# A change to a kernel

A Trainium2 kernel in Tile for eight cores. Each change is traced through the code before it is run; then its result is given, and at the end why.

## The inputs

From the reference program:

~~~python
D_MODEL = 1024
BATCH = 1
SEQ = 512
DEPTH = 1
D_SC = 512
SC_KERNEL = 3
D_POOL = 512
POOL_WINDOWS = (2, 4, 8, 16)
N_POOL_GROUPS = 4
POOL_GROUP = D_POOL // N_POOL_GROUPS
POOL_OUT_GROUP = D_MODEL // N_POOL_GROUPS
D_CONF = 512
CONF_KERNEL = 31
N_DIFF_HEADS = 4
DIFF_HEAD_DIM = 64
D_DIFF_QK = N_DIFF_HEADS * 2 * DIFF_HEAD_DIM
D_DIFF_V = N_DIFF_HEADS * 2 * DIFF_HEAD_DIM
Q_BLOCK = 128
N_BRANCHES = 4
N_IN = 3 * D_SC + D_POOL + 2 * D_CONF + 2 * D_DIFF_QK + D_DIFF_V + N_BRANCHES * D_MODEL
D_FF = 2816
FFN_KERNEL = 3
EPS = 1e-6
kernel_name = "hybrid_parallel_gated_mixers"
_first_inputs = setup_float32
_narrow_inputs = setup_float32
~~~

The reference program's inputs, by name, type and shape, before any split over the cores:

~~~text
x: bfloat16 [1, 512, 1024]
mix_norm: bfloat16 [1, 1024]
w_in: bfloat16 [1, 1024, 8704]
sc_conv: bfloat16 [1, 3, 512]
sc_out: bfloat16 [1, 512, 1024]
pool_w: bfloat16 [1, 4, 128, 256]
pool_scale: bfloat16 [1, 1024]
conf_conv: bfloat16 [1, 31, 512]
conf_conv_b: bfloat16 [1, 512]
conf_ln_g: bfloat16 [1, 512]
conf_ln_b: bfloat16 [1, 512]
conf_out: bfloat16 [1, 512, 1024]
q_norm: bfloat16 [1, 64]
k_norm: bfloat16 [1, 64]
lambda_q1: bfloat16 [1, 64]
lambda_k1: bfloat16 [1, 64]
lambda_q2: bfloat16 [1, 64]
lambda_k2: bfloat16 [1, 64]
diff_subln: bfloat16 [1, 128]
diff_out: bfloat16 [1, 512, 1024]
w_o: bfloat16 [1, 1024, 1024]
ffn_norm: bfloat16 [1, 1024]
ffn_up: bfloat16 [1, 1024, 5632]
ffn_conv: bfloat16 [1, 3, 5632]
ffn_down: bfloat16 [1, 2816, 1024]
~~~

## The kernel

This version passes the check below.

~~~python
import numpy as np
from concourse import bass, mybir
from concourse.libnrt import ArmIdentity
from concourse.kernels.custom_comms.operand import get_peer_info
BF = mybir.dt.bfloat16
FP16 = mybir.dt.float16
F32 = mybir.dt.float32
ALL = ("core_a", "core_b", "hbm")
Q4 = ("core_a", "core_b")
GROUP = [list(range(8))]
ACT = mybir.ActivationFunctionType
OP = mybir.AluOpType
EPS = 1e-6
NEG = -1e30
HALO = 32
OWN = 256
LOC = HALO + OWN
S = 512
def input_shard_spec():
    return {
        "sc_conv": (None, None, Q4),
        "sc_out": (None, None, Q4),
        "pool_w": (None, Q4, None, None),
        "pool_scale": (None, Q4),
        "conf_conv": (None, None, Q4),
        "conf_conv_b": (None, Q4),
        "conf_ln_g": (None, Q4),
        "conf_ln_b": (None, Q4),
        "conf_out": (None, None, Q4),
        "diff_out": (None, None, Q4),
        "ffn_down": (None, ALL, None),
    }
def _cores():
    return {a.logical: a.pa for a in (ArmIdentity(k, n=128) for k in range(128))}
def _bf16(a):
    import ml_dtypes
    return np.ascontiguousarray(a.astype(ml_dtypes.bfloat16))
def _halo():
    out = np.ones((2, 96, 1), np.float32)
    out[0, 0:HALO] = 0.0
    return out
def _bands():
    out = np.zeros((8, 128, 512), np.float32)
    s = np.arange(128)[:, None]
    t = np.arange(128)[None, :]
    for g, w in enumerate((2, 4, 8, 16)):
        inside = (s <= t) & (s > t - w)
        edge = inside / np.minimum(t + 1, w) - (s == t)
        inner = inside / w - (s == t)
        before = (s - 128 > t - w) / w
        for h in range(2):
            o = out[2 * g + h]
            o[:, 0:128] = inner if h else edge
            o[:, 128:256] = inner
            o[:, 256:384] = before
            if h:
                o[0:HALO, 384:512] = before[128 - HALO:]
    return out
def kernel(tc, ins, outs):
    nc = tc.nc
    pid = nc.partition_id()
    q4 = nc.snap(pid // 2)
    half = nc.snap(pid % 2)
    E = mybir.EngineType
    with tc.sbuf_pool(name="sb", bufs=1) as pool, tc.psum_pool(name="ps", bufs=7) as psum:
        with tc.manual_schedule(engines={E.PE, E.DVE, E.Activation, E.Pool, E.SP}):
            _body(tc, nc, pool, psum, ins, outs, pid, q4, half)
def _body(tc, nc, pool, psum, ins, outs, pid, q4, half):
    def sb(shape, name, dt=BF, tag=None):
        return pool.tile(shape, dt, name=name, tag=tag or name)
    def ps():
        return psum.tile([128, 512], F32, name="ps", tag="ps")
    def psb(dt=BF):
        return psum.tile([128, 1024], dt, name="psb", tag="ps")
    mm, tr = nc.tensor.matmul, nc.tensor.transpose
    V, A, P = nc.vector, nc.scalar, nc.gpsimd
    AX = mybir.AxisListType.X
    I32 = mybir.dt.int32
    ident_d = nc.inline_tensor(_bf16(np.eye(128)), name="ident_c")
    later_d = nc.inline_tensor(np.stack([np.zeros((128, 1), np.float32), np.ones((128, 1), np.float32)]), name="later_c")
    bands_d = nc.inline_tensor(_bf16(_bands()), name="bands_c")
    halo_d = nc.inline_tensor(_halo(), name="halo_c")
    xw = sb([96, 3, 1024], "xw")
    ident = sb([128, 128], "ident")
    hm = sb([96, 1], "hm", F32)
    ones_bf = sb([128, 128], "ones_bf")
    V.memset(ones_bf[:], 1.0)
    ones_row = ones_bf[:].unsqueeze(1).broadcast_to([128, 4, 128])
    junk = sb([128, 1024], "junk")
    xin = ins["x"][0]
    nc.sync.dma_start(out=xw[:, 1, :], in_=xin[bass.ds(half * 256 + 64, 96), :])
    nc.gpsimd.dma_start(out=ident[:], in_=ident_d[:, :])
    nc.scalar.dma_start(out=xw[HALO:96, 0, :], in_=xin[bass.ds(half * 256, 64), :])
    A.activation(junk[:, 0:1], ones_bf[:, 0:1], ACT.Sqrt)
    nc.sync.dma_start(out=xw[0:HALO, 0, :], in_=xin[bass.ds(half * 224, HALO), :])
    nc.scalar.dma_start(out=xw[:, 2, :], in_=xin[bass.ds(half * 256 + 160, 96), :])
    nc.scalar.dma_start(out=hm[:], in_=halo_d[bass.ds(half, 1), :, :].rearrange("o p n -> (o p) n"))
    later = sb([128, 1], "later", F32)
    nc.scalar.dma_start(out=later[:], in_=later_d[bass.ds(half, 1), :, :].rearrange("o p n -> (o p) n"))
    parB = sb([32, 128], "parB")
    V.memset(parB[:], 0.0)
    eps = sb([128, 1], "eps", F32)
    V.memset(eps[:], EPS)
    nhalf = sb([128, 2], "nhalf", F32)
    V.memset(nhalf[:], -0.5)
    qTz = sb([128, 2, 256], "qTz", FP16)
    V.memset(qTz[:], 0.0)
    parA = sb([8, 128], "parA")
    parC = sb([31, 128], "parC")
    parD = sb([10, 128], "parD")
    parK = sb([2, 128], "parK")
    fcv = sb([6, 352], "fcv")
    nc.gpsimd.dma_start(out=parC[:, :], in_=ins["conf_conv"][0])
    nc.gpsimd.dma_start(out=parA[:, :], in_=ins["mix_norm"][0].rearrange("(k p) -> k p", p=128))
    R = {n: i for i, n in enumerate(("conf_conv_b", "conf_ln_g", "conf_ln_b", "diff_subln",
                                     "lambda_q1", "lambda_k1", "lambda_q2", "lambda_k2", "sc_conv"))}
    def prow(eng, n, cols=128, c0=0, rows=1):
        src = ins[n][0] if rows > 1 else ins[n][:, :]
        return eng.dma_start(out=parB[R[n]:R[n] + rows, c0:c0 + cols], in_=src)
    for n in ("conf_conv_b", "lambda_q1", "lambda_k1", "lambda_q2", "lambda_k2"):
        prow(nc.gpsimd, n, 64 if n[0] == "l" else 128)
    chain = []
    def load(out, in_, depth=3):
        d = nc.sync.dma_start(out=out, in_=in_)
        if len(chain) >= depth:
            tc.add_manual_dep(d.ins, chain[-depth].ins.name, mybir.DependencyInfo(mybir.DependencyClass.Sync, mybir.DependencyReason.DATA), reason="pace")
        chain.append(d)
    wz_src = ins["w_in"][0][:, 0:4608].rearrange("(k p) (i q n) -> p k i q n", p=128, i=9, q=4)
    wz = sb([128, 8, 9, 128], "wz")
    slot = {"q": 0, "k": 1, "a": 2, "g": 3, "v": 4, "pool": 5, "b": 6, "c": 7, "x": 8}
    col = {"b": 0, "c": 1, "x": 2, "pool": 3, "a": 4, "g": 5, "q": 6, "k": 7, "v": 8}
    def load_z(n):
        load(out=wz[:, :, slot[n], :], in_=wz_src[:, :, col[n], bass.ds(q4, 1), :], depth=2 if n in "cxb" else 4)
    def wzt(n, k):
        return wz[:, k, slot[n], :]
    masks = sb([128, 896], "masks")
    bands = sb([128, 512], "bands")
    for n in ("q", "k", "g"):
        load_z(n)
    for d in range(2):
        nc.sync.dma_start(out=parK[0:1, 64 * d:64 * d + 64], in_=ins["q_norm"][:, :])
        nc.sync.dma_start(out=parK[1:2, 64 * d:64 * d + 64], in_=ins["k_norm"][:, :])
    for n in ("a", "v", "pool", "c"):
        load_z(n)
    load_z("x")
    load_z("b")
    wg = sb([128, 8, 4, 256], "wg")
    wg_src = ins["w_in"][0][:, 4608:8704].rearrange("(k p) (b q n) -> p k b q n", p=128, b=4, q=4)
    def load_g(b):
        for k in (0, 4):
            load(out=wg[:, k:k + 4, b, :], in_=wg_src[:, k:k + 4, b, bass.ds(q4, 1), :])
    load_g(1)
    nc.sync.dma_start(out=bands[:], in_=bands_d[bass.ds(pid, 1), :, :].rearrange("o p n -> (o p) n"))
    pw = sb([128, 256], "pw")
    nc.sync.dma_start(out=pw[:], in_=ins["pool_w"][0, 0])
    nc.sync.dma_start(out=parD[0:2, :], in_=ins["pool_scale"][0].rearrange("(a p) -> a p", p=128))
    nc.sync.dma_start(out=parD[2:10, :], in_=ins["ffn_norm"][0].rearrange("(k p) -> k p", p=128))
    fc_src = ins["ffn_conv"][0].rearrange("t (g n) -> t g n", g=2)
    wout = {}
    xo = sb([64, 1024], "xo")
    for t, (n, b) in enumerate((("sc_out", 0), ("conf_out", 2), ("diff_out", 3))):
        load_g(b)
        wout[n] = sb([128, 4, 256], n)
        load(out=wout[n][:], in_=ins[n][0].rearrange("(q p) n -> p q n", p=128))
        nc.sync.dma_start(out=fcv[2 * t:2 * t + 2, :], in_=fc_src[t, :, bass.ds(pid * 352, 352)])
    for h in range(2):
        nc.sync.dma_start(out=xo[h * 32:(h + 1) * 32, :], in_=ins["x"][0, bass.ds(pid * 32 + h * 256, 32), :])
    wo = sb([128, 8, 1024], "wo")
    wo_src = ins["w_o"][0].rearrange("(k p) n -> p k n", p=128)
    def load_wo(parts):
        for n, k in parts:
            load(out=wo[:, k:k + 4, n:n + 256], in_=wo_src[:, k:k + 4, n:n + 256], depth=3)
    wo_parts = [(n, k) for n in range(0, 1024, 256) for k in (0, 4)]
    load_wo(wo_parts[:6])
    wup = sb([128, 8, 2, 352], "wup")
    wup_src = ins["ffn_up"][0].rearrange("(k p) (g n) -> p k g n", p=128, g=2)
    FT = [(0, 128), (128, 128), (256, 96)]
    wdn = sb([128, 3, 1024], "wdn")
    def held(d, after):
        tc.add_manual_dep(d.ins, after.ins.name, mybir.DependencyInfo(mybir.DependencyClass.Sync, mybir.DependencyReason.DATA), reason="late")
    def load_wup(parts, after):
        for j, (g, k) in enumerate(parts):
            load(out=wup[:, k:k + 2, g, :], in_=wup_src[:, k:k + 2, g, bass.ds(pid * 352, 352)], depth=4)
            if j == 0 and after is not None:
                held(chain[-1], after)
    def load_wdn(after):
        for i, (o, n) in enumerate(FT):
            load(out=wdn[0:n, i, :], in_=ins["ffn_down"][0, o:o + n, :])
            if i == 0:
                held(chain[-1], after)
    stall = sb([128, 8, 4], "stall", F32)
    h2T = [sb([128, 8, 256], f"h2T{h}") for h in range(2)]
    rball = [sb([128, 256], f"rball{h}") for h in range(2)]
    gat = sb([128, 4, OWN], "gat")
    gsc = sb([128, 4, OWN], "gsc")
    gcf = sb([128, 4, OWN], "gcf")
    mrow = [sb([128, 8, 32], f"mrow{a}") for a in range(2)]
    kT = sb([128, 512], "kT", FP16)
    vpeer = sb([128, 2, 128], "vpeer")
    import contextlib
    es = contextlib.ExitStack()
    cc = es.enter_context(tc.collective(replica_groups=GROUP, shared_outs=[t[:] for t in (stall, gsc, gat, gcf, *mrow, kT, vpeer, *h2T, *rball)], sems=14))
    cores = _cores()
    def to_peer(out, in_, sem):
        for arm in tc.SwitchCoreId([mybir.EngineType.Pool], n=128):
            to = get_peer_info(arm.pa, cores[arm.logical ^ 1])
            cc.remote_dma(out, in_, remote_sem=sem, local_sem=cc.sems[8], pid=to.peer_pid, routing_id=to.peer_routing_id, dma_engine_mask=to.peer_dma_mask)
    def to_row_half(g, sem):
        for arm in tc.SwitchCoreId([mybir.EngineType.Pool], n=128):
            q = arm.logical % 8 // 2
            to = [get_peer_info(arm.pa, cores[arm.logical ^ x]) for x in (2, 4, 6)]
            free, masks_ = 0xFFFF, [0, 0, 0]
            for i, n in ((1, 4), (2, 4), (0, 8)):
                for b in range(16):
                    if n and (to[i].peer_dma_mask & free) >> b & 1:
                        masks_[i] |= 1 << b
                        free &= ~(1 << b)
                        n -= 1
                assert n == 0
            cc.remote_dma_fused([bass.RemoteDMATransfer(dma_engine_mask=m, srcs=[g[:, q, :]], dsts=[bass.Dst(g[:, q, :], rid=t.peer_routing_id, pnc=t.peer_pid, write_sem=sem.sem)])
                                 for t, m in zip(to, masks_)], local_sem=cc.sems[8])
    REP = "R p f -> S p R f"
    def rsqrt_pool(out, ssum, mul, n):
        V.tensor_scalar(out, ssum, mul, EPS, OP.mult, OP.add)
        P.tensor_tensor(out, out, nhalf[0:out.shape[0], 0:n], OP.pow)
    warm = psum.tile([128, 512], F32, name="warm", tag="warm", bufs=1)
    def warm_up(n):
        for _ in range(n):
            mm(warm[:], ones_bf[:], ones_row, start=True, stop=True)
    warm_up(8)
    ident16 = sb([128, 128], "ident16", FP16)
    V.tensor_copy(ident16[:], ident[:])
    ppA = sb([128, 8], "ppA", F32)
    wcol = sb([128, 31], "wcol")
    parps = psb()
    tr(parps[:, 0:31], parC[:, :], ident[0:31, 0:31])
    tr(parps[:, 32:40], parA[:, :], ident[0:8, 0:8])
    warm_up(3)
    dconv = sb([128, 31, 128], "dconv")
    def diag_pool(j0, n):
        P.affine_select(dconv[:, j0:j0 + n, :], wcol[:, j0:j0 + n].unsqueeze(2).broadcast_to([128, n, 128]),
                        pattern=[[0, n], [1, 128]], compare_op=OP.is_equal, fill=0.0, base=0, channel_multiplier=-1)
    ssum = sb([128, 6], "ssum", F32)
    rstd = sb([128, 3], "rstd", F32)
    junk2 = sb([128, 512], "junk2")
    diag = sb([96, 3, 96], "diag", FP16)
    hL = sb([128, 8, LOC], "hL", FP16)
    hps = [ps() for _ in range(7)] + [warm]
    def squares(t):
        A.activation(junk[0:96, 0:512], xw[:, t, 0:512], ACT.Square, scale=1.0 / 32, accum_out=ssum[0:96, t:t + 1])
        V.tensor_tensor_reduce(junk2[0:96, :], xw[:, t, 512:], xw[:, t, 512:], 1.0 / 1024, EPS, OP.mult, OP.add, ssum[0:96, 3 + t:4 + t])
    def root(t):
        A.activation(rstd[0:96, t:t + 1], ssum[0:96, t:t + 1], ACT.Sqrt, bias=ssum[0:96, 3 + t:4 + t])
    def scaled_identity(t):
        V.reciprocal(rstd[0:96, t:t + 1], rstd[0:96, t:t + 1])
        if t == 0:
            V.tensor_scalar(diag[:, t, :], ident[0:96, 0:96], rstd[0:96, t:t + 1], hm[:, 0:1], OP.mult, OP.mult)
        else:
            V.tensor_scalar(diag[:, t, :], ident[0:96, 0:96], rstd[0:96, t:t + 1], None, OP.mult)
    def transpose_own(t):
        for k in range(8):
            mm(hps[k][:, t * 96:(t + 1) * 96], xw[:, t, k * 128:(k + 1) * 128], diag[:, t, :], start=True, stop=True)
    squares(1)
    root(1)
    squares(0)
    V.tensor_copy(wcol[:], parps[:, 0:31])
    V.tensor_copy(ppA[:], parps[:, 32:40])
    scaled_identity(1)
    root(0)
    squares(2)
    scaled_identity(0)
    root(2)
    scaled_identity(2)
    for t in (1, 0, 2):
        transpose_own(t)
        if t == 1:
            for k in range(6):
                mm(hps[k][:, LOC:LOC + 128], ones_bf[:], ones_bf[:], start=True, stop=True)
    P.memset(masks[:, 256:896], 0.0)
    for c in (256, 768):
        P.affine_select(masks[:, c:c + 128], masks[:, c:c + 128], pattern=[[-1, 128]], compare_op=OP.is_ge, fill=-NEG, base=0, channel_multiplier=1)
    diag_pool(0, 16)
    diag_pool(16, 15)
    prow(nc.gpsimd, "sc_conv", rows=3)
    for n in ("diff_subln", "conf_ln_g", "conf_ln_b"):
        prow(nc.gpsimd, n)
    for k in range(8):
        if k % 2 == 0:
            V.tensor_scalar(hL[:, k, :], hps[k][:, 0:LOC], ppA[:, k:k + 1], None, OP.mult)
        else:
            A.activation(hL[:, k, :], hps[k][:, 0:LOC], ACT.Copy, scale=ppA[:, k:k + 1])
    for c in (0, 384):
        V.tensor_scalar(masks[:, c:c + 256], later[:].broadcast_to([128, 256]), NEG, -NEG, OP.mult, OP.add)
    kq = ps()
    for t in range(2):
        for k in range(8):
            mm(kq[:, t * 256:(t + 1) * 256], hL[:, k, HALO + t * 128:HALO + (t + 1) * 128],
               wz[:, k, 0:2, :].rearrange("p a b -> p (a b)"), start=k == 0, stop=k == 7)
    ksq = sb([128, 512], "ksq")
    kss = sb([128, 8], "kss", F32)
    krs = sb([128, 8], "krs", F32)
    A.activation(junk[:, 0:1], ones_bf[:, 0:1], ACT.Tanh)
    A.activation(ksq[:], kq[:], ACT.Square)
    V.tensor_reduce(kss[:], ksq[:].rearrange("p (t d) -> p t d", d=64), AX, OP.add)
    aps, gps = ps(), ps()
    NC_ = OWN + 30
    for k in range(8):
        mm(gps[:, 0:NC_], wzt("g", k), hL[:, k, 2:LOC], start=k == 0, stop=k == 7)
    kgps = psb()
    tr(kgps[:, 0:2], parK[:], ident[0:2, 0:2])
    for k in range(8):
        mm(aps[:, 0:NC_], wzt("a", k), hL[:, k, 2:LOC], start=k == 0, stop=k == 7)
    th = sb([128, NC_], "th")
    A.activation(th[:], gps[:, 0:NC_], ACT.Tanh, scale=0.5)
    xv = sb([128, 8], "nx", F32)
    y = sb([128, 8], "ny", F32)
    t_ = sb([128, 8], "nt", F32)
    kqn = sb([128, 512], "kqn", FP16)
    yg = sb([128, NC_], "yg")
    kgc = sb([128, 2], "kgc", F32)
    kg = sb([128, 1], "kg", F32)
    V.tensor_scalar(xv[:], kss[:], 1.0 / 64, EPS, OP.mult, OP.add)
    V.tensor_scalar(t_[:].bitcast(I32), xv[:].bitcast(I32), 1, None, OP.logical_shift_right)
    V.tensor_scalar(y[:].bitcast(I32), t_[:].bitcast(I32), -1.0, float(0x5F3759DF), OP.mult, OP.add)
    NIT = 3
    for it in range(NIT):
        V.tensor_tensor(t_[:], y[:], y[:], OP.mult)
        V.scalar_tensor_tensor(t_[:], t_[:], -0.5, xv[:], OP.mult, OP.mult)
        V.scalar_tensor_tensor(krs[:] if it == NIT - 1 else y[:], t_[:], 1.5, y[:], OP.add, OP.mult)
        if it == 1:
            V.tensor_copy(kgc[:], kgps[:, 0:2])
    V.tensor_scalar(kg[:], kgc[:, 0:1], kgc[:, 1:2], -0.125, OP.mult, OP.mult)
    V.tensor_tensor(kqn[:].rearrange("p (t d) -> p t d", d=64), kq[:].rearrange("p (t d) -> p t d", d=64),
                    krs[:].unsqueeze(2).broadcast_to([128, 8, 64]), OP.mult)
    V.scalar_tensor_tensor(yg[:], th[:], 1.0, aps[:, 0:NC_], OP.add, OP.mult)
    vz = sb([128, 2, 2, 128], "vz")
    def vz_rows(i):
        v_ = ps()
        for t in range(2):
            for k in range(8):
                mm(v_[:, t * 128:t * 128 + 128], hL[:, k, HALO + t * 128:HALO + (t + 1) * 128], wz[:, k, 4 + i, :], start=k == 0, stop=k == 7)
        A.copy(vz[:, i, :, :], v_[:, 0:256].rearrange("p (t n) -> p t n", t=2))
    vz_rows(0)
    to_peer(vpeer[:], vz[:, 0, :, :], cc.sems[6])
    vz_rows(1)
    ktp = psb(FP16)
    for i in range(4):
        tr(ktp[:, i * 128:(i + 1) * 128], kqn[:, i * 128:(i + 1) * 128], ident16[:])
    cps = ps()
    for j in range(16):
        mm(cps[:, 0:OWN], dconv[:, j, :], yg[:, j:j + OWN], start=j == 0, stop=False)
    ktv = ktp[:, 0:512].rearrange("p (t qk n) -> p t qk n", t=2, qk=2)
    V.tensor_scalar(kT[:, 256:512].rearrange("p (t n) -> p t n", t=2), ktv[:, :, 1, :], kg[:, 0:1], None, OP.mult)
    V.tensor_copy(qTz[0:64, 0, :].rearrange("p (t n) -> p t n", t=2), ktv[0:64, :, 0, :])
    V.tensor_copy(qTz[64:128, 1, :].rearrange("p (t n) -> p t n", t=2), ktv[64:128, :, 0, :])
    to_peer(kT[:, 0:256], kT[:, 256:512], cc.sems[5])
    for j in range(16, 31):
        mm(cps[:, 0:OWN], dconv[:, j, :], yg[:, j:j + OWN], start=False, stop=j == 30)
    pp = sb([128, 32], "pp", F32)
    parps = psb()
    tr(parps[:, 0:32], parB[:], ident[0:32, 0:32])
    V.tensor_copy(pp[:], parps[:, 0:32])
    def par(n, i=0, p=128):
        return pp[0:p, R[n] + i:R[n] + i + 1]
    lp = sb([64, 2], "lp")
    V.tensor_tensor(lp[:, 0:1], par("lambda_q1", p=64), par("lambda_k1", p=64), OP.mult)
    V.tensor_tensor(lp[:, 1:2], par("lambda_q2", p=64), par("lambda_k2", p=64), OP.mult)
    yc2 = sb([128, 2 * OWN], "yc2")
    A.activation(yc2[:, 0:OWN], cps[:, 0:OWN], ACT.Identity, bias=par("conf_conv_b"), scale=0.5)
    A.activation(yc2[:, OWN:], yc2[:, 0:OWN], ACT.Square)
    def own(g):
        return g[:, bass.ds(q4, 1), :].rearrange("p o f -> p (o f)")
    ccps, cxps, cbps = ps(), ps(), ps()
    def sc_mm(p_, n, lo):
        for k in range(8):
            mm(p_[:, 0:LOC - lo], wzt(n, k), hL[:, k, lo:LOC], start=k == 0, stop=k == 7)
    sc_mm(ccps, "c", 30)
    c_sb = sb([128, 258], "c_sb")
    A.copy(c_sb[:], ccps[:, 0:258])
    lps = ps()
    mm(lps[:, 0:2], ones_bf[0:64, 0:128], lp[:], start=True, stop=True)
    le = sb([128, 2], "le", F32)
    A.activation(le[:], lps[:, 0:2], ACT.Exp)
    nlam = sb([128, 1], "nlam", F32)
    V.tensor_scalar(nlam[:], le[:, 1:2], le[:, 0:1], -0.2, OP.subtract, OP.add)
    hzp = ps()
    for k in range(8):
        mm(hzp[0:HALO, 0:128], hL[:, k, 0:HALO], wzt("pool", k), start=k == 0, stop=k == 7)
    zph = sb([HALO, 128], "zph")
    A.copy(zph[:], hzp[0:HALO, 0:128])
    stp = lps
    for i in range(4):
        mm(stp[:, 4 + i:5 + i], yc2[:, i * 128:(i + 1) * 128], ones_bf[:, 0:1], start=True, stop=True)
    st = sb([128, 4], "st", F32)
    V.tensor_copy(st[:], stp[:, 4:8])
    cc.wait_inc(cc.sems[5], 16, acquire=[kT[:, 0:256]])
    cc.remote_dma_broadcast_einops(stall[:], st[:], local_sem=cc.sems[8], remote_sem=cc.sems[0], repeat=REP)
    sc_mm(cxps, "x", 30)
    tiles = ((0, 384), (1, 512))
    rl = sb([128, 4], "rl", F32)
    lsum = sb([128, 4], "lsum", F32)
    nmx = sb([128, 4], "nmx", F32)
    p_t = []
    for t, nk in tiles:
        for m in range(2):
            i = t * 2 + m
            sps = ps()
            mm(sps[:, 0:nk], qTz[:, m, t * 128:(t + 1) * 128], kT[:, 0:nk], start=True, stop=True)
            ns = sb([128, nk], f"ns{i}", F32)
            V.tensor_tensor_reduce(ns[:], masks[:, t * 384:t * 384 + nk], sps[:, 0:nk], 1.0, 3.0e38, OP.add, OP.min, nmx[:, i:i + 1])
            p = sb([128, nk], f"p{i}")
            A.activation(p[:], ns[:], ACT.Exp, bias=nmx[:, i:i + 1], scale=-1.0, accum_out=lsum[:, i:i + 1])
            p_t.append(p)
    a_sb = []
    def softmax_out(t, nk):
        V.reciprocal(rl[:, 2 * t:2 * t + 2], lsum[:, 2 * t:2 * t + 2])
        a1 = sb([128, nk], f"a1{t}")
        V.tensor_scalar(a1[:], p_t[2 * t][:], rl[:, 2 * t:2 * t + 1], None, OP.mult)
        a2 = sb([128, nk], f"a2{t}")
        V.tensor_scalar(a2[:], p_t[2 * t + 1][:], rl[:, 2 * t + 1:2 * t + 2], nlam[:, 0:1], OP.mult, OP.mult)
        a = sb([128, nk], f"a{t}")
        V.tensor_tensor(a[:], a1[:], a2[:], OP.add)
        a_sb.append(a)
    softmax_out(*tiles[0])
    softmax_out(*tiles[1])
    cc.wait_inc(cc.sems[6], 16, acquire=[vpeer[:]])
    cc.wait_inc(cc.sems[0], 16, acquire=[stall[:]])
    sc_mm(cbps, "b", 32)
    tot = sb([128, 4], "tot", F32)
    V.tensor_reduce(tot[:], stall[:].rearrange("p (q h) f -> p h f q", h=2)[:, bass.ds(half, 1), :, :], AX, OP.add)
    mv = sb([128, 6], "mv", F32)
    V.tensor_scalar(mv[:, 0:2], tot[:, 0:2], 1.0 / 512, None, OP.mult)
    V.tensor_tensor(mv[:, 2:4], mv[:, 0:2], mv[:, 0:2], OP.mult)
    V.scalar_tensor_tensor(mv[:, 2:4], tot[:, 2:4], 1.0 / 512, mv[:, 2:4], OP.mult, OP.subtract)
    rsqrt_pool(mv[:, 4:6], mv[:, 2:4], 1.0, 2)
    cx = sb([128, 258], "cx")
    V.tensor_tensor(cx[:], c_sb[:], cxps[:, 0:258], OP.mult)
    sc1 = sb([128, OWN], "sc1")
    V.tensor_scalar(sc1[:], cx[:, 2:258], par("sc_conv", 2), None, OP.mult)
    V.scalar_tensor_tensor(mv[:, 2:4], mv[:, 0:2], -1.0, mv[:, 4:6], OP.mult, OP.mult)
    dg = sb([128, 4, 128], "dg")
    for i in range(2):
        V.tensor_scalar(dg[:, i, :], ident[:], mv[:, 4 + i:5 + i], None, OP.mult)
        V.tensor_scalar(dg[:, 2 + i, :], ident[:], mv[:, 2 + i:3 + i], None, OP.mult)
    V.scalar_tensor_tensor(sc1[:], cx[:, 1:257], par("sc_conv", 1), sc1[:], OP.mult, OP.add)
    V.scalar_tensor_tensor(sc1[:], cx[:, 0:256], par("sc_conv", 0), sc1[:], OP.mult, OP.add)
    V.tensor_tensor(own(gsc), sc1[:], cbps[:, 0:OWN], OP.mult)
    to_row_half(gsc, cc.sems[1])
    sg = sb([128, 1], "sg", F32)
    V.tensor_scalar(sg[:], par("diff_subln"), 0.8, None, OP.mult)
    hgb = sb([128, 2], "hgb", F32)
    V.tensor_scalar(hgb[:], pp[:, R["conf_ln_g"]:R["conf_ln_g"] + 2], 0.5, None, OP.mult)
    def gate_mm(b, cols=(0, 1), gp=None):
        gp = gp or ps()
        for a in cols:
            for k in range(8):
                mm(gp[:, a * 256:(a + 1) * 256], wg[:, k, b, a * 128:(a + 1) * 128], hL[:, k, HALO:], start=k == 0, stop=k == 7)
        return gp
    tg = {}
    def gate_act(b, gp):
        t = sb([128, S], f"gt{b}")
        tg[b] = t
        return A.activation(t[:], gp[:], ACT.Tanh, scale=0.5)
    g1 = gate_mm(1)
    gate_act(1, g1)
    atps = []
    g0 = None
    for t, nk in tiles:
        atp = psb()
        for j in range(nk // 128):
            tr(atp[:, j * 128:(j + 1) * 128], a_sb[t][:, j * 128:(j + 1) * 128], ident[:])
        atps.append(atp)
        g0 = gate_mm(0, (t,), g0)
    aT = []
    for t, nk in tiles:
        at = sb([128, nk], f"aT{t}")
        A.copy(at[:], atps[t][:, 0:nk])
        aT.append(at)
    ops = ps()
    for t, nk in tiles:
        for j in range(nk // 128):
            mm(ops[:, t * 128:(t + 1) * 128], aT[t][:, j * 128:(j + 1) * 128], vpeer[:, j, :] if j < 2 else vz[:, 0, j - 2, :], start=j == 0, stop=j == nk // 128 - 1)
    mps = ps()
    mm(mps[:], ones_bf[:, 0:128], dg[:].rearrange("p a b -> p (a b)"), start=True, stop=True)
    oss = sb([128, 2], "oss", F32)
    ors = sb([128, 2], "ors", F32)
    ojk = sb([128, 128], "ojk")
    for t in range(2):
        A.activation(ojk[:], ops[:, t * 128:(t + 1) * 128], ACT.Square, accum_out=oss[:, t:t + 1])
    gate_act(0, g0)
    rsqrt_pool(ors[:], oss[:], 1.0 / 128, 2)
    ycn = sb([128, OWN], "ycn")
    V.tensor_tensor(ycn[:], yc2[:, 0:OWN], mps[:, 0:OWN], OP.mult)
    V.tensor_tensor(ycn[:], ycn[:], mps[:, OWN:], OP.add)
    on = sb([128, 2, 128], "on")
    for t in range(2):
        V.tensor_scalar(on[:, t, :], ops[:, t * 128:(t + 1) * 128], ors[:, t:t + 1], None, OP.mult)
    yt = sb([128, OWN], "yt")
    A.activation(yt[:], ycn[:], ACT.Tanh, bias=hgb[:, 1:2], scale=hgb[:, 0:1])
    ya = sb([128, OWN], "ya")
    V.tensor_scalar(ya[:], ycn[:], hgb[:, 0:1], hgb[:, 1:2], OP.mult, OP.add)
    gcf_i = V.scalar_tensor_tensor(own(gcf), yt[:], 1.0, ya[:], OP.add, OP.mult)
    to_row_half(gcf, cc.sems[3])
    pps = ps()
    mm(pps[:, 0:128], vz[:, 1, 0, :], bands[:, 0:128], start=True, stop=False)
    mm(pps[:, 0:128], zph[:], bands[0:HALO, 384:512], start=False, stop=True)
    mm(pps[:, 128:256], vz[:, 1, 1, :], bands[:, 128:256], start=True, stop=False)
    mm(pps[:, 128:256], vz[:, 1, 0, :], bands[:, 256:384], start=False, stop=True)
    g2 = gate_mm(2)
    gate_act(2, g2)
    upl = sb([128, OWN], "upl")
    A.copy(upl[:], pps[:, 0:256])
    ppD = sb([128, 16], "ppD", F32)
    fcw = sb([128, 3, 8], "fcw", F32)
    V.memset(fcw[:], 0.0)
    parps = psb()
    tr(parps[:, 0:10], parD[:], ident[0:10, 0:10])
    for i, (o, n) in enumerate(FT):
        tr(parps[0:n, 16 + i * 8:16 + i * 8 + 6], fcv[:, o:o + n], ident[0:6, 0:6])
    V.tensor_copy(ppD[:, 0:10], parps[:, 0:10])
    tpl = sb([128, S], "tpl")
    for a in range(2):
        V.tensor_scalar(tpl[:, a * 256:(a + 1) * 256], tg[1][:, a * 256:(a + 1) * 256], 1.0, ppD[:, a:a + 1], OP.add, OP.mult)
    g3 = gate_mm(3, (0,))
    otp = psb()
    for t in range(2):
        tr(otp[:, t * 128:(t + 1) * 128], on[:, t, :], ident[:])
    gate_mm(3, (1,), g3)
    uat_i = A.activation(own(gat), otp[:, 0:OWN], ACT.Copy, scale=sg[:, 0:1])
    for n, after in ((6, gcf_i), (7, uat_i)):
        load_wo(wo_parts[n:n + 1])
        held(chain[-1], after)
    load_wup([(g, k) for k in (0, 2) for g in range(2)], None)
    gate_act(3, g3)
    to_row_half(gat, cc.sems[2])
    for i, g in ((3, gcf), (1, gsc), (2, gat)):
        cc.wait_inc(cc.sems[i], 16, acquire=[g[:]])
    merged = sb([128, S], "merged")
    yps = ps()
    for a in range(2):
        mm(yps[:, a * 256:(a + 1) * 256], pw[:, a * 128:(a + 1) * 128], upl[:], start=True, stop=True)
    V.tensor_tensor(merged[:], tpl[:], yps[:], OP.mult)
    xTo = sb([128, 512], "xTo")
    xtp = psb()
    for k in range(8):
        tr(xtp[:, k * 64:(k + 1) * 64], xo[:, k * 128:(k + 1) * 128], ident[0:64, 0:64])
    A.copy(xTo[:], xtp[:, 0:512])
    mb = [sb([128, S], f"mb{i}") for i in range(3)]
    branches = ((2, "conf_out", gcf), (0, "sc_out", gsc), (3, "diff_out", gat))
    A.activation(junk[:, 0:1], ones_bf[:, 0:1], ACT.Sqrt)
    def gated(i, a):
        b, n, g = branches[i]
        yps = ps()
        c = slice(a * 256, a * 256 + 256)
        for k in range(4):
            mm(yps[:, 0:256], wout[n][:, k, a * 128:(a + 1) * 128], g[:, k, :], start=k == 0, stop=k == 3)
        V.scalar_tensor_tensor(mb[i][:, c], tg[b][:, c], 1.0, yps[:, 0:256], OP.add, OP.mult)
    def add(i, a):
        c = slice(a * 256, a * 256 + 256)
        return V.tensor_tensor(merged[:, c], merged[:, c], mb[i][:, c], OP.add)
    for a in range(2):
        gated(0, a)
        gated(1, a)
        add(0, a)
        gated(2, a)
        add(1, a)
        merged_i = add(2, a)
        cc.remote_dma_broadcast_einops(mrow[a][:], merged[:, a * 256:a * 256 + 256], local_sem=cc.sems[8], remote_sem=cc.sems[4 + 3 * a], rearrange="R p (S f) -> S p R f")
        load_wup([(g, 4 + 2 * a) for g in range(2)], merged_i)
    warm_up(1)
    for a in range(2):
        cc.wait_inc(cc.sems[4 + 3 * a], 16, acquire=[mrow[a][:]])
    V.tensor_copy(fcw[:, 0:2, 0:6], parps[:, 16:32].rearrange("p (a b) -> p a b", b=8)[:, :, 0:6])
    V.tensor_copy(fcw[0:96, 2, 0:6], parps[0:96, 32:38])
    fch = sb([128, 3, 8], "fch", F32)
    V.tensor_scalar(fch[:], fcw[:], 0.5, None, OP.mult)
    x1 = sb([128, 512], "x1")
    x1s = [sb([128, 8, 32], f"x1s{h}") for h in range(2)]
    x1g = [sb([128, 8, 32], f"x1g{h}") for h in range(2)]
    rbo = [sb([128, 32], f"rbo{h}") for h in range(2)]
    std = sb([128, 64], "std", F32)
    def by_half(t, h):
        return t.rearrange("p (k h f) -> p h k f", h=2, f=32)[:, h]
    sps = ps()
    part = [[ps(), ps()] for _ in range(2)]
    xr = sb([128, 512], "xr", F32)
    def wo_mm(i, a):
        for n in range(4):
            for k in range(4):
                mm(part[i][a][:, n * 64:(n + 1) * 64], wo[:, 2 * k + a, (4 * i + n) * 128:(4 * i + n + 1) * 128], mrow[a][:, 2 * k:2 * k + 2, :], start=k == 0, stop=k == 3)
    for i in range(2):
        wo_mm(i, 0)
        c = slice(i * 256, i * 256 + 256)
        V.scalar_tensor_tensor(xr[:, c], part[i][0][:, 0:256], 0.5, xTo[:, c], OP.mult, OP.add)
    for i in range(2):
        wo_mm(i, 1)
    def x1_part(h, i):
        c = slice(i * 256, i * 256 + 256)
        V.scalar_tensor_tensor(by_half(x1[:, c], h), by_half(part[i][1][:, 0:256], h), 0.5, by_half(xr[:, c], h), OP.mult, OP.add)
    def x1g_part(h, lo, hi, sem):
        V.tensor_tensor(x1g[h][:, lo:hi], by_half(x1[:], h)[:, lo:hi], ppD[:, 2 + lo:2 + hi].unsqueeze(2).broadcast_to([128, hi - lo, 32]), OP.mult)
        if sem is not None:
            to_all_rows(h, lo, hi, sem)
    def to_all_rows(h, lo, hi, sem):
        cc.remote_dma_broadcast_einops(h2T[h][:, lo:hi], x1g[h][:, lo:hi], local_sem=cc.sems[8], remote_sem=cc.sems[sem], repeat="R p k f -> S p k (R f)")
    def norm_factor(h):
        c = slice(h * 32, h * 32 + 32)
        for n in range(8):
            mm(sps[:, c], ones_bf[:, 0:128], x1s[h][:, n, :], start=n == 0, stop=n == 7)
        A.activation(std[:, c], sps[:, c], ACT.Sqrt, bias=eps[:, 0:1], scale=1.0 / 1024)
        with nc.allow_low_precision(reason="the root is in float32, only the factor is rounded to bf16"):
            i = V.reciprocal(rbo[h][:], std[:, c])
        cc.remote_dma_broadcast_einops(rball[h][:], rbo[h][:], local_sem=cc.sems[8], remote_sem=cc.sems[11 + h], repeat="R p f -> S p (R f)")
        return i
    for i in range(2):
        x1_part(0, i)
        x1g_part(0, 4 * i, 4 * i + 4, 9 + i)
    A.activation(x1s[0][:], by_half(x1[:], 0), ACT.Square)
    x1_part(1, 0)
    x1_part(1, 1)
    A.activation(x1s[1][:], by_half(x1[:], 1), ACT.Square)
    warm_up(2)
    norm_factor(0)
    x1g_part(1, 0, 8, 13)
    warm_up(1)
    load_wdn(norm_factor(1))
    A.activation(junk[:, 0:1], ones_bf[:, 0:1], ACT.Tanh)
    for m, t in ((9, h2T[0][:, 0:4]), (10, h2T[0][:, 4:8]), (11, rball[0][:]), (13, h2T[1][:]), (12, rball[1][:])):
        cc.wait_inc(cc.sems[m], 16, acquire=[t])
    cc.wait_inc(cc.sems[8], 80 + 8 * P.remote_dma_broadcast_local_sem_inc, acquire_for_writing=[st[:], merged[:], gsc[:], gat[:], gcf[:], kT[:, 256:512], vz[:, 0, :, :], x1g[0][:], x1g[1][:], rbo[0][:], rbo[1][:]], block_collective=True)
    es.close()
    late = sb([128, 9216], "late", tag="wz")
    h2 = late[:, 0:8 * 514].rearrange("p (k t) -> p k t", k=8)
    pieces = [(0, 0, 4), (0, 4, 4), (1, 0, 4), (1, 4, 2), (1, 6, 2)]
    NP = len(pieces)
    rc = [sb([128, 8, nb, 32], f"rc{q}") for q, (h, b0, nb) in enumerate(pieces)]
    resw = [sb([32, 8192], f"res{h}", tag=("wg", "wo")[h]) for h in range(2)]
    res = [resw[h][:, b0 * 1024:(b0 + nb) * 1024].rearrange("p (r c) -> p r c", r=8) for h, b0, nb in pieces]
    es = contextlib.ExitStack()
    cc = es.enter_context(tc.collective(replica_groups=GROUP, shared_outs=[t[:] for t in rc + resw], sems=2 * NP + 1))
    V.memset(h2[:, :, 0:2], 0.0)
    def norm_rows(h):
        for k in range(8):
            eng = V if h == 0 or k > 5 else P
            eng.tensor_tensor(h2[:, k, 2 + h * 256:258 + h * 256].rearrange("p (r f) -> p r f", r=8), h2T[h][:, k, :].rearrange("p (r f) -> p r f", r=8),
                              rball[h][:].rearrange("p (r f) -> p r f", r=8), OP.mult)
    act = [sb([128, 3, 256], f"act{h}") for h in range(2)]
    u0 = sb([128, 2, 258], "u0")
    V.memset(u0[:, :, 0:2], 0.0)
    def up_mm(i, h):
        o, n = FT[i]
        u = [ps(), ps()]
        raw = (i, h) == (0, 0)
        for g, k in [(g, k) for k in range(8) for g in range(2)] if raw else [(g, k) for g in range(2) for k in range(8)]:
            rhs = h2T[0][:, k, :] if raw else h2[:, k, h * 256:h * 256 + 258]
            mm(u[g][0:n, 0:256 if raw else 258], wup[:, k, g, o:o + n], rhs, start=k == 0, stop=k == 7)
        if not raw:
            return [u[g][0:n, 0:258] for g in range(2)]
        norm_rows(0)
        for g in range(2):
            V.tensor_tensor(u0[0:n, g, 2:].rearrange("p (r f) -> p r f", f=32), u[g][0:n, 0:256].rearrange("p (r f) -> p r f", f=32),
                            rball[0][0:n].rearrange("p (r f) -> p r f", r=8), OP.mult)
        return [u0[0:n, g, :] for g in range(2)]
    order = [(i, h) for h in range(2) for i in range(3)]
    live = {}
    x1r = sb([128, 2, 256], "x1r")
    def value(j, tap, start=False):
        i, h = order[j]
        n, v, src = FT[i][1], live[j]["v"], live[j]["u"][0]
        if tap == 2:
            A.activation(v[0:n, :], src[:, 2:258], ACT.Copy, scale=fch[0:n, i, 4:5])
        else:
            V.scalar_tensor_tensor(v[0:n, :], src[:, tap:tap + 256], fch[0:n, i, 2 * tap:2 * tap + 1], v[0:n, :], OP.mult, OP.add)
    def gates(j):
        i, h = order[j]
        n, src = FT[i][1], live[j]["u"][1]
        for tap in (2, 0, 1):
            A.activation(live[j][tap][0:n, :], src[:, tap:tap + 256], ACT.Copy, scale=fcw[0:n, i, 2 * tap + 1:2 * tap + 2])
    def gate_add(j, tap):
        n, w = FT[order[j][0]][1], live[j][2]
        V.tensor_tensor(w[0:n, :], w[0:n, :], live[j][tap][0:n, :], OP.add)
    def tanh_of(j):
        n = FT[order[j][0]][1]
        A.activation(live[j]["t"][0:n, :], live[j]["v"][0:n, :], ACT.Tanh)
    def glu(j):
        i, h = order[j]
        n, t, v = FT[i][1], live[j]["t"], live[j]["v"]
        V.scalar_tensor_tensor(t[0:n, :], t[0:n, :], 1.0, v[0:n, :], OP.add, OP.mult)
    def product(j, eng):
        i, h = order[j]
        n = FT[i][1]
        eng.tensor_tensor(act[h][0:n, i, :], live[j]["t"][0:n, :], live[j][2][0:n, :], OP.mult)
    last = len(order) - 1
    for j, (i, h) in enumerate(order):
        live[j] = {m: sb([128, 256], f"c{m}{i}{h}", tag=f"c{m}{i}") for m in ("v", "t", 0, 1, 2)}
        live[j]["u"] = up_mm(i, h)
        value(j, 2)
        if j:
            tanh_of(j - 1)
            gate_add(j - 1, 0)
        gates(j)
        value(j, 1)
        if j:
            gate_add(j - 1, 1)
        if j == last:
            value(j, 0)
            glu(j - 1)
        elif j:
            glu(j - 1)
            value(j, 0)
        else:
            value(j, 0)
            norm_rows(1)
            for h_ in range(2):
                P.tensor_copy(x1r[:, h_, :].rearrange("p (k f) -> p k f", f=32), by_half(x1[:], h_))
        if j:
            product(j - 1, P)
    tanh_of(last)
    gate_add(last, 0)
    gate_add(last, 1)
    glu(last)
    product(last, V)
    dn = [late[:, 4128 + h * 2048 + b0 * 256:4128 + h * 2048 + (b0 + nb) * 256].rearrange("p (a n) -> p a n", a=nb) for h, b0, nb in pieces]
    def down_mm(q):
        h, b0, nb = pieces[q]
        dps = []
        per = nb // 2
        for b in range(2):
            dp = ps()
            for a in range(per):
                n8 = b0 + b * per + a
                for i, (o, n) in enumerate(FT):
                    mm(dp[:, a * 256:(a + 1) * 256], wdn[0:n, i, n8 * 128:(n8 + 1) * 128], act[h][0:n, i, :], start=i == 0, stop=i == 2)
            dps.append(dp)
        per *= 256
        o = dn[q].rearrange("p a n -> p (a n)")
        A.copy(o[:, 0:per], dps[0][:, 0:per])
        V.tensor_copy(o[:, per:], dps[1][:, 0:per])
        cc.remote_dma_broadcast_einops(rc[q][:], dn[q], local_sem=cc.sems[2 * NP], remote_sem=cc.sems[q], rearrange="R p a (S f) -> S p R a f")
    out_v = outs[0][0].rearrange("(h r f) n -> h f r n", h=2, r=8)
    fo = {}
    def part_rows(q):
        h, b0, nb = pieces[q]
        cc.wait_inc(cc.sems[q], 16, acquire=[rc[q][:]])
        op = ps()
        c = nb * 32
        mm(op[0:c, 0:128], x1r[:, h, b0 * 32:(b0 + nb) * 32], ident[:], start=True, stop=False)
        for r in range(8):
            mm(op[0:c, 0:128], rc[q][:, r, :, :].rearrange("p a f -> p (a f)"), ident[:], start=False, stop=r == 7)
        fo[q] = sb([c, 128], f"fo{q}")
        (V.tensor_copy if q % 2 == 0 else A.copy)(fo[q][:], op[0:c, 0:128])
        for arm in tc.SwitchCoreId([mybir.EngineType.Pool], n=128):
            r = arm.logical % 8
            to = get_peer_info(arm.pa, cores[arm.logical - r])
            engines = [b for b in range(16) if to.peer_dma_mask >> b & 1][:8]
            cc.remote_dma_fused([bass.RemoteDMATransfer(dma_engine_mask=sum(1 << b for b in engines[a::nb]), srcs=[fo[q][a * 32:(a + 1) * 32, :]],
                                                        dsts=[bass.Dst(res[q][:, r, a * 128:(a + 1) * 128], rid=to.peer_routing_id, pnc=to.peer_pid, write_sem=cc.sems[NP + q].sem)])
                                 for a in range(nb)], local_sem=cc.sems[2 * NP])
    def store(q):
        h, b0, nb = pieces[q]
        cc.wait_inc(cc.sems[NP + q], 64, acquire=[res[q]])
        eng = nc.sync if q % 2 == 0 else nc.scalar
        eng.dma_start(out=out_v[h][:, :, b0 * 128:(b0 + nb) * 128], in_=res[q])
    for q in range(4):
        down_mm(q)
    part_rows(0)
    down_mm(4)
    for q in range(1, NP):
        part_rows(q)
    cc.wait_inc(cc.sems[2 * NP], (8 + P.remote_dma_broadcast_local_sem_inc) * NP, acquire_for_writing=dn + [f[:] for f in fo.values()], block_collective=True)
    with tc.If(pid == 0):
        for q in range(NP):
            store(q)
    es.close()
~~~

## The check

Each version is built for the chip and then run in the instruction-level simulator with its race detector on. The run must end, and the outputs must be finite and agree with the reference within bounds. A version can fail by a data race, a semaphore race, a deadlock, NaN or inf, wrong values, a read of memory that it has not written, or a refusal by the build. The simulator fills memory that was never written with NaN and refuses most reads of bytes that still belong to an earlier tile. Tile gives a tile its slot at its first write; tiles of one tag take their slots in the order in which the code first writes them, while other ready work may be reordered; a deadlock over slots is found when the kernel is built.

## Change 1, to the kernel above

~~~diff
--- before.py
+++ after.py
@@ -279,8 +279,9 @@
     P.memset(masks[:, 256:896], 0.0)
     for c in (256, 768):
         P.affine_select(masks[:, c:c + 128], masks[:, c:c + 128], pattern=[[-1, 128]], compare_op=OP.is_ge, fill=-NEG, base=0, channel_multiplier=1)
-    diag_pool(0, 16)
-    diag_pool(16, 15)
+    DT = 7
+    diag_pool(DT, 12)
+    diag_pool(DT + 12, 12)
     prow(nc.gpsimd, "sc_conv", rows=3)
     for n in ("diff_subln", "conf_ln_g", "conf_ln_b"):
         prow(nc.gpsimd, n)
@@ -291,6 +292,8 @@
             A.activation(hL[:, k, :], hps[k][:, 0:LOC], ACT.Copy, scale=ppA[:, k:k + 1])
     for c in (0, 384):
         V.tensor_scalar(masks[:, c:c + 256], later[:].broadcast_to([128, 256]), NEG, -NEG, OP.mult, OP.add)
+    wc32 = sb([128, DT], "wc32", F32)
+    V.tensor_copy(wc32[:], wcol[:, 0:DT])
     kq = ps()
     for t in range(2):
         for k in range(8):
@@ -347,15 +350,25 @@
     for i in range(4):
         tr(ktp[:, i * 128:(i + 1) * 128], kqn[:, i * 128:(i + 1) * 128], ident16[:])
     cps = ps()
-    for j in range(16):
-        mm(cps[:, 0:OWN], dconv[:, j, :], yg[:, j:j + OWN], start=j == 0, stop=False)
+    for j in range(DT, 19):
+        mm(cps[:, 0:OWN], dconv[:, j, :], yg[:, j:j + OWN], start=j == DT, stop=False)
     ktv = ktp[:, 0:512].rearrange("p (t qk n) -> p t qk n", t=2, qk=2)
     V.tensor_scalar(kT[:, 256:512].rearrange("p (t n) -> p t n", t=2), ktv[:, :, 1, :], kg[:, 0:1], None, OP.mult)
     V.tensor_copy(qTz[0:64, 0, :].rearrange("p (t n) -> p t n", t=2), ktv[0:64, :, 0, :])
     V.tensor_copy(qTz[64:128, 1, :].rearrange("p (t n) -> p t n", t=2), ktv[64:128, :, 0, :])
     to_peer(kT[:, 0:256], kT[:, 256:512], cc.sems[5])
-    for j in range(16, 31):
-        mm(cps[:, 0:OWN], dconv[:, j, :], yg[:, j:j + OWN], start=False, stop=j == 30)
+    acc = [sb([128, OWN], f"acc{i}", F32) for i in range(2)]
+    accb = sb([128, 2, OWN], "accb")
+    for j in range(DT):
+        src, w, i = yg[:, j:j + OWN], wc32[:, j:j + 1], j % 2
+        if j < 2:
+            V.tensor_scalar(acc[i][:], src, w, None, OP.mult)
+        else:
+            V.scalar_tensor_tensor(accb[:, i, :] if j >= DT - 2 else acc[i][:], src, w, acc[i][:], OP.mult, OP.add)
+    for j in range(19, 31):
+        mm(cps[:, 0:OWN], dconv[:, j, :], yg[:, j:j + OWN], start=False, stop=False)
+    for i in range(2):
+        mm(cps[:, 0:OWN], ident[:], accb[:, 1 - i, :], start=False, stop=i == 1)
     pp = sb([128, 32], "pp", F32)
     parps = psb()
     tr(parps[:, 0:32], parB[:], ident[0:32, 0:32])
@@ -612,19 +625,26 @@
             i = V.reciprocal(rbo[h][:], std[:, c])
         cc.remote_dma_broadcast_einops(rball[h][:], rbo[h][:], local_sem=cc.sems[8], remote_sem=cc.sems[11 + h], repeat="R p f -> S p (R f)")
         return i
+    def raw_mm(ks):
+        for k in ks:
+            for g in range(2):
+                mm(raw0[g][:, 0:256], wup[:, k, g, 0:128], h2T[0][:, k, :], start=k == 0, stop=k == 7)
     for i in range(2):
         x1_part(0, i)
         x1g_part(0, 4 * i, 4 * i + 4, 9 + i)
     A.activation(x1s[0][:], by_half(x1[:], 0), ACT.Square)
     x1_part(1, 0)
     x1_part(1, 1)
-    A.activation(x1s[1][:], by_half(x1[:], 1), ACT.Square)
     warm_up(2)
     norm_factor(0)
+    A.activation(x1s[1][:], by_half(x1[:], 1), ACT.Square)
     x1g_part(1, 0, 8, 13)
     warm_up(1)
+    raw0 = [ps(), ps()]
+    raw_mm(range(4))
     load_wdn(norm_factor(1))
     A.activation(junk[:, 0:1], ones_bf[:, 0:1], ACT.Tanh)
+    raw_mm(range(4, 8))
     for m, t in ((9, h2T[0][:, 0:4]), (10, h2T[0][:, 4:8]), (11, rball[0][:]), (13, h2T[1][:]), (12, rball[1][:])):
         cc.wait_inc(cc.sems[m], 16, acquire=[t])
     cc.wait_inc(cc.sems[8], 80 + 8 * P.remote_dma_broadcast_local_sem_inc, acquire_for_writing=[st[:], merged[:], gsc[:], gat[:], gcf[:], kT[:, 256:512], vz[:, 0, :, :], x1g[0][:], x1g[1][:], rbo[0][:], rbo[1][:]], block_collective=True)
@@ -649,11 +669,10 @@
     V.memset(u0[:, :, 0:2], 0.0)
     def up_mm(i, h):
         o, n = FT[i]
-        u = [ps(), ps()]
         raw = (i, h) == (0, 0)
-        for g, k in [(g, k) for k in range(8) for g in range(2)] if raw else [(g, k) for g in range(2) for k in range(8)]:
-            rhs = h2T[0][:, k, :] if raw else h2[:, k, h * 256:h * 256 + 258]
-            mm(u[g][0:n, 0:256 if raw else 258], wup[:, k, g, o:o + n], rhs, start=k == 0, stop=k == 7)
+        u = raw0 if raw else [ps(), ps()]
+        for g, k in [] if raw else [(g, k) for k in range(8) for g in range(2)] if (i, h) == (1, 0) else [(g, k) for g in range(2) for k in range(8)]:
+            mm(u[g][0:n, 0:258], wup[:, k, g, o:o + n], h2[:, k, h * 256:h * 256 + 258], start=k == 0, stop=k == 7)
         if not raw:
             return [u[g][0:n, 0:258] for g in range(2)]
         norm_rows(0)
~~~

### Trace

1. The diff, hunk by hunk.
- Diagonals: `DT = 7`; `diag_pool` now fills `dconv` rows 7..18 and 19..30.
- New `wc32` [128,7] F32, copied from `wcol`.
- Convolution: PE taps 7..30 go into `cps`. VectorE taps 0..6 go through `acc0`, `acc1` (F32) and `accb` (bf16), which two identity matmuls add into `cps`.
- Tail of the first collective: new `raw_mm` into `raw0` (two tiles of tag `ps`), reading `wup` and `h2T[0]`. The square into `x1s[1]` moves behind `norm_factor(0)`.
- `up_mm`: the raw case takes `raw0` and issues no matmul; order (1,0) now interleaves g inside k.

2. Is every `dconv` row that is read also written? `diag_pool(7, 12)` covers 7..18 and `diag_pool(19, 12)` covers 19..30. The loops read `range(DT, 19)` and `range(19, 31)`. Rows 0..6 are neither written nor read. The sets agree.

3. Do the VectorE taps come out right? j=0 writes `acc[0]` and j=1 writes `acc[1]`. Then j=2 and j=4 extend `acc[0]`, and j=3 extends `acc[1]`. j=5 satisfies `j >= DT - 2`, so it writes `accb[:, 1, :]` from `acc[1]`; j=6 writes `accb[:, 0, :]` from `acc[0]`. The chains are 0,2,4,6 and 1,3,5, seven taps in all. Both halves of `accb` are written before `mm(cps..., ident[:], accb[:, 1 - i, :])` reads them. The weight is a [128,1] F32 pointer scalar in SBUF, `yg` has 286 columns, and the largest slice is 6..262. All of this is legal and in bounds.

4. Accumulation in `cps`: `start=j == DT` is on the first PE tap, the middle taps carry neither flag, and `stop=i == 1` is on the last identity matmul. `ident` is symmetric and bf16, like `accb`, so the matmul adds `accb` unchanged. The Trainium skill's PSUM page says a matmul without `first_mm` adds where the bit is set, and nothing else starts a group in that bank meanwhile. The scale matches too: `wc32` holds the same bf16 weights as the diagonals. The extra rounding of two partial sums to bf16 is of the order of `yg`'s own rounding.

5. Space: two `acc` of 1024 B, `accb` of 1024 B and `wc32` of 28 B, about 3.1 KB per partition. The growth is small.

6. PSUM slots of tag `ps` at the tail. First writes in code order are `part[0][0]`, `part[1][0]`, `part[0][1]`, `part[1][1]`, `sps` (in `norm_factor(0)`), `raw0[0]`, `raw0[1]`. That makes seven tiles for `bufs=7`. The earlier holders, the `yps` of `gated` and `xtp`, are consumed by VectorE and ScalarE work that waits on nothing after this point. `warm` has its own tag and buffer. `norm_factor(1)` reuses `sps` and asks for no new slot. No cycle is visible.

7. Does moving the square of half 1 break `norm_factor`? `norm_factor(0)` reads only `x1s[0]`, squared before it. `norm_factor(1)` reads `x1s[1]`, squared before that call. Data order is intact.

8. `wup` for `raw_mm`: k 0..3 come from the `load_wup([(g, k) for k in (0, 2) ...])` call. k 4..7 come from the two calls in the `for a in range(2)` loop, held behind `merged_i`. All are local DMA writes issued earlier in the code, so ordinary dependencies order them.

9. Who writes `h2T[0]`, and which line makes those bytes readable? The writer is `to_all_rows`: `cc.remote_dma_broadcast_einops(h2T[h][:, lo:hi], x1g[h][:, lo:hi], ..., remote_sem=cc.sems[sem], ...)`. For h=0 it is called with (0,4) and semaphore 9, then (4,8) and semaphore 10. The columns come from eight cores (`R p k f -> S p k (R f)`), 32 columns from each, so 7/8 of the bytes read on a core are put there by peers' DMAs. The matching lines on the receiver are the `(9, h2T[0][:, 0:4])` and `(10, h2T[0][:, 4:8])` entries of the loop around `cc.wait_inc(cc.sems[m], 16, acquire=[t])`.

10. Where do the reads stand against those waits? `raw_mm(range(4))` comes after `raw0 = [ps(), ps()]`, before `load_wdn(norm_factor(1))`; `raw_mm(range(4, 8))` follows the dummy Tanh. The `for m, t in (...)` loop comes after both. Trip k=0, g=0 reads `h2T[0][:, 0, :]`, all 256 columns, with semaphore 9 not yet awaited. Trip k=3 still belongs to semaphore 9, and trips k=4..7 to semaphore 10, also not awaited. In the version before, the raw matmuls stood in `up_mm`, behind both waits and `es.close()`.

11. Could something else order them? The candidates are the semaphores that PE's earlier work has followed. `mrow` was acquired on 4 and 7, but that only says the peers sent their merged rows, which precedes their `x1g`. `norm_factor(0)` on PE depends on local `x1s[0]`. The local broadcast call names `h2T[0]`, but its local completion concerns this core's sends and says nothing about the seven peers' arrivals. The DMA page of the Trainium skill gives only the full completion increment as proof that data has landed. In this code that increment is observed only in the later `wait_inc`. A later acquire in program order follows the reads and cannot hold them back. The suspicion stands.

12. What is met first? The read of `h2T[0]` and the peers' writes to it are unordered on every schedule, which is a data race. On a schedule where PE arrives early, the bytes have also never been written, since `h2T0` has its own tag. That depends on timing; the missing order does not. No deadlock follows, because the reads wait for nothing remote.

13. Remaining place: in `up_mm`, `u = raw0` keeps 128 rows and columns 0..255, the same shape the raw case read before. Order (1,0) interleaves two different banks, each with its own start and stop. This is sound.

14. The convolution split, slots and flags hold. The fault to expect is the moved raw matmuls reading `h2T[0]` ahead of the waits on semaphores 9 and 10. The forecast is a data race report, with an unwritten read as the lesser alternative.

Verdict before the run: it fails with a data race (chance of passing: 5 in 100).

### Result

The version failed with a data race.

~~~text
concourse.bass_interp.WorkerRaceCondition: Worker process crashed during simulation: 1 (exit code 1), 2 (exit code 1), 3 (exit code 1), 4 (exit code 1), 5 (exit code 1), 6 (exit code 1), 7 (exit code 1), 8 (exit code 1)
Worker 1 raised bass_rust.RaceCondition: Multi-core race on h2T0_228: prior op issued by core 0, current op issued by core 0 (detected on core 0)
READ(h2T0_228) without proper synchronization with prior op WRITE(h2T0_228) that updates collective_9_88 to 2, but this READ only waited on collective_9_88 >= 0.
Prior Instruction I-1579 :  PL RemoteDMABroadcastHostgenTriggerAnt wait:S[DVE_88]>=116 out=[dt.bfloat16@h2T0_228_set:[[2048, 128], [1, 1024]]] in=[dt.bfloat16@x1g0_1500_set:[[256, 128], [1, 128]]] contiguous_bytes=64 remote_sem=110 remote_sem_name=collective_9_88 local_sem_update=SyncUpdate(sync_type='semaphore', id=109, ant_name='collective_8_88', update_mode='sem-add-imm', update_value=16, update_reg=None) src_stride_d=0 src_stride_i=262144 src_stride_j=64 dst_stride_s=64 dst_stride_i=262144 dst_stride_j=512 dim_i=128 dim_j=4 dst_shared=False cce=0 cce_dtype=0 replica_group_size=8 port_peer_ [cut]
Current Instruction I-1605 :  PE Matmult out=[dt.float32@ps_1603_set:[[512, 128], [1, 256]]] in=[dt.bfloat16@h2T0_228_set:[[2048, 128], [1, 256]], dt.bfloat16@wup_225_set:[[5632, 128], [1, 128]]] start_tensor_calc=True stop_tensor_calc=False tile_size=(128, 128) tile_position=(0, 0) ldweights=False  layer=timed_kernel
Prior Instruction Traceback:
File "kernel.py", line 67, in kernel
_body(tc, nc, pool, psum, ins, outs, pid, q4, half)
File "kernel.py", line 634, in _body
x1g_part(0, 4 * i, 4 * i + 4, 9 + i)
File "kernel.py", line 616, in x1g_part
to_all_rows(h, lo, hi, sem)
File "kernel.py", line 618, in to_all_rows
cc.remote_dma_broadcast_einops(h2T[h][:, lo:hi], x1g[h][:, lo:hi], local_sem=cc.sems[8], remote_sem=cc.sems[sem], repeat="R p k f -> S p k 
~~~

## Trying a fix

Steps 9 to 11 found this: I-1605 reads `h2T0_228` having waited only for `collective_9_88 >= 0`, while I-1579 raises it to 2 of 16. The repair must place the acquires of semaphores 9 and 10 before the matmuls that read their column blocks.

~~~diff
--- before.py
+++ after.py
@@ -642,9 +642,11 @@
     warm_up(1)
     raw0 = [ps(), ps()]
+    cc.wait_inc(cc.sems[9], 16, acquire=[h2T[0][:, 0:4]])
     raw_mm(range(4))
     load_wdn(norm_factor(1))
     A.activation(junk[:, 0:1], ones_bf[:, 0:1], ACT.Tanh)
+    cc.wait_inc(cc.sems[10], 16, acquire=[h2T[0][:, 4:8]])
     raw_mm(range(4, 8))
-    for m, t in ((9, h2T[0][:, 0:4]), (10, h2T[0][:, 4:8]), (11, rball[0][:]), (13, h2T[1][:]), (12, rball[1][:])):
+    for m, t in ((11, rball[0][:]), (13, h2T[1][:]), (12, rball[1][:])):
         cc.wait_inc(cc.sems[m], 16, acquire=[t])
     cc.wait_inc(cc.sems[8], 80 + 8 * P.remote_dma_broadcast_local_sem_inc, acquire_for_writing=[st[:], merged[:], gsc[:], gat[:], gcf[:], kT[:, 256:512], vz[:, 0, :, :], x1g[0][:], x1g[1][:], rbo[0][:], rbo[1][:]], block_collective=True)
~~~

Each read of `h2T[0]` now follows the full 16 of its semaphore. TensorE may wait for peers before `norm_factor(1)`, but the sends on 9 and 10 precede that call on every core and need nothing from its matmuls, so no cycle forms. Four `part` tiles, `sps` and two `raw0` tiles make 7 tiles for 7 slots. The remaining risk is a later fault that the early stop hid, such as one in the convolution's values; it looks small. Chance of passing: 88 in 100.

The patched version passed the check.

The run confirms that acquires of semaphores 9 and 10 ahead of the two `raw_mm` calls suffice in the simulator; the patched version was not run on a chip. This cures the fault. In the patched version TensorE's matmuls in `norm_factor(1)` stand behind a wait for peers. Calling `raw_mm(range(4))` after `norm_factor(1)`, its acquire still before it, would avoid that. No run tested the convolution hunks alone.

## Why change 1 failed

By default a `cc.wait_inc` holds no engine; of this core's accesses of the acquired buffer, only those that come later in the code wait, as settled from the tools' source. Before the change the raw matmuls came later.

On a chip this is harm, not only a checker's objection: PE has no wait on that semaphore, and the DMA page lets only the full completion count prove that data landed, so the matmuls can take stale rows into `raw0`. Not run on a chip.

The trace in hindsight. The outcome and the cause were both reached, and steps 9 to 11 decided it. Step 6 lists the earlier slot holders incompletely: it leaves out `parps`, also of tag `ps`, which the two `fcw` copies still read just before the `wo_mm` calls; its conclusion holds. The message names core 0's own push where the trace stressed the peers'; both lack the same wait. The unwritten read of step 12 was not seen, since the detector stopped first. The patched version keeps the convolution split, the `raw0` slots and the reordered square, so the simulator accepts what steps 2 to 7 and 13 closed. The trace named no second fault, and none appeared.

To carry over. When matmuls are moved ahead in a kernel that receives by remote push, check that each buffer they read that a remote push fills is acquired by a `wait_inc` that stands before them in the code, since a later one holds none of them back.
